# A change to a kernel

A Trainium2 kernel in raw Bass. Each change is traced through the code before it is run; then its result is given, and at the end why.

## The inputs

From the reference program:

~~~python
D_MODEL = 1024
BATCH = 1
SEQ = 512
DEPTH = 1
MEM_LEN = 256
EPS = 1e-6
NEG_INF = -1e30
BIG = 1e30
NSA_HEADS = 16
NSA_GROUPS = 4
NSA_HPG = NSA_HEADS // NSA_GROUPS
NSA_DH = 64
NSA_SCALE = NSA_DH ** -0.5
CMP_BLOCK = 32
CMP_STRIDE = 16
CMP_HIDDEN = 128
SEL_BLOCK = 64
SEL_TOPK = 16
N_LOCAL_FORCED = 2
WINDOW = 512
SEL_QBLOCK = 32
WIN_QBLOCK = 128
ML_HEADS = 4
ML_DH = 128
ML_CHUNK = 64
CONV_WIDTH = 4
MEM_HEADS = 4
MEM_DH = 128
MEM_SCALE = MEM_DH ** -0.5
D_FF = -(-8 * D_MODEL // (3 * 256)) * 256
N_BRANCH = 3
NSA_Q = NSA_HEADS * NSA_DH
NSA_KV = NSA_GROUPS * NSA_DH
ML_W = ML_HEADS * ML_DH
MEM_W = MEM_HEADS * MEM_DH
IN_SPLITS = (NSA_Q, 6 * NSA_KV, 3 * NSA_HEADS, 3 * ML_W, 2 * ML_HEADS, ML_W, MEM_W, N_BRANCH * D_MODEL)
IN_WIDTH = NSA_Q + 6 * NSA_KV + 3 * NSA_HEADS + 3 * ML_W + 2 * ML_HEADS + ML_W + MEM_W + N_BRANCH * D_MODEL
DEPTH_2 = 2
N_MIXERS = 2
POOL_WINDOWS = (2, 4, 8, 16)
N_POOL_GROUPS = len(POOL_WINDOWS)
CONV_KERNEL = 31
LN_EPS = 1e-5
def setup_inputs(seed=0):
    out = dict(first_inputs(seed))
    for name, value in second_inputs(seed + 1).items():
        if name != "x":
            out[name + "_2"] = value
    return out
def setup_inputs(seed=0):
    import zlib
    import numpy as np
    out = dict(_drawn_inputs(seed))
    spreads = {}
    factors = {'cmp_pe_k': 64.0,
     'ml_conv_b': 16.502,
     'g_mem': 4.814,
     'pool_b_2': 5.307,
     'conv_b_pw1_2': 8.0,
     'conv_b_dw_2': 4.986,
     'conv_ln_g_2': 3.067,
     'conv_ln_b_2': 8.0,
     'conv_b_pw2_2': 5.831,
     'cmp_w1_k': 3.752,
     'cmp_w2_k': 3.827,
     'cmp_pe_v': 8.0,
     'ml_head_g': 7.723}
    for name, (base, spread) in spreads.items():
        noise = np.random.default_rng([zlib.crc32(name.encode()), seed]).standard_normal(out[name].shape)
        drawn = base * np.exp(spread * noise) if base else spread * noise
        out[name] = __import__('jax').numpy.asarray(drawn.astype(out[name].dtype))
    for name, factor in factors.items():
        out[name] = (out[name] * factor).astype(out[name].dtype)
    return out
~~~

## The kernel

This version passes the check below. Parts that the changes do not touch are left out, as marked.

~~~python
from contextlib import ExitStack
import numpy as np
import concourse.bass as bass
from concourse import mybir
F32 = mybir.dt.float32
F32R = mybir.dt.float32r
ALU = mybir.AluOpType
ACT = mybir.ActivationFunctionType
AX_X = mybir.AxisListType.X
P = 128
T = 512
D = 1024
KT = D // P
# ... lines 14 to 16 left out
UC = 256
UNIT = KT * UC
# ... lines 19 to 25 stand in the diff
EPS = 1e-6
LN_EPS = 1e-5
TAPS = 31
PAD = TAPS // 2
OUT_T = 112
BLOCKS = [(OUT_T * _b, min(OUT_T, T - OUT_T * _b), min(max(OUT_T * _b - 8, 0), T - P)) for _b in range(5)]
NB = len(BLOCKS)
# ... lines 33 to 42 left out
UNITS = [("mem", 0, UC, "mem_k"), ("mem", 256, UC, "mem_k"), ("mem", 512, UC, "mem_v"), ("mem", 768, UC, "mem_v"),
# ... lines 44 to 51 left out
for _u, (_, _, _, _kind) in enumerate(UNITS):
# ... lines 53 to 57 left out
for _u in UNITS:
# ... lines 59 to 73 left out
PER_FFN = 2 * UP_STEPS + 12
U_FFN = [0] * 5
U_FFN[0] = U_WOUT + 4
U_FFN[1] = U_FFN[0] + PER_FFN
U_POOL = U_FFN[1] + PER_FFN
U_FFN[2] = U_POOL + 2
U_FFN[3] = U_FFN[2] + PER_FFN
U_PW1 = U_FFN[3] + PER_FFN
U_PW2 = U_PW1 + 8
U_FFN[4] = U_PW2 + 4
N_UNITS = U_FFN[4] + PER_FFN
STEPS = [(br, qb, hh) for br in range(2) for qb in reversed(range(TT)) for hh in range(HPG)]
# ... lines 86 to 90 left out
GATE_BANK = (4, 0)
# ... lines 92 to 96 left out
HALF = KT * P
# ... lines 98 to 120 stand in the diff
DVE_TILES, PH_TILES = (0, 2, 4), (1, 3, 5, 6, 7)
# ... lines 122 to 129 left out
HI_POST_MIX, HI_POST_FFN, HI_POOLED, HI_POOL_OUT, HI_CONV_IN, HI_LN, HI_CONV_OUT = (8 * _i for _i in range(7))
# ... lines 131 to 133 left out
class Chain:
    def __init__(self, sem):
        self.sem, self.n, self.made = sem, 0, 0
    def link(self, eng, ins):
        self.step(ins)
        eng.wait_ge(self.sem, self.n)
# ... lines 140 to 143 left out
    def enter(self, i, first, per):
        self.base, self.per, self.made = self.n, per, 0
        self.n = (i - first) * per + self.base
    def leave(self, turns):
        assert self.made == self.per, (self.made, self.per)
        self.n = self.base + turns * self.per
def constants():
# ... lines 151 to 162 left out
    band = np.zeros((P, 4, len(BLOCKS), OUT_T), np.float32)
    for g in range(4):
        w = 2 << g
        for b, (first, n, t0) in enumerate(BLOCKS):
            t = first + np.arange(n)[None, :]
            src = t0 + p[:, None]
# ... lines 169 to 199 left out
def build(nc, A, const_in, invcount_in, out):
    with ExitStack() as ctx:
        def sem(name):
            return ctx.enter_context(nc.semaphore(name))
        base = (nc.sbuf_base + 63) // 64 * 64
        limit = nc.sbuf_usable_end
        def at(name, shape, off, dt=F32):
            n = 4
            for s in shape[1:]:
                n *= s
            assert off + n <= limit, (name, off, n, limit)
            return nc.alloc_sbuf_tensor_at(name, shape, dt, offset=off)
        KB = 1024
# ... lines 213 to 216 left out
        h_hi = at("h_hi", [P, KT, T], H0, F32R)
        h_lo = at("h_lo", [P, KT, T], H0 + 16 * KB, F32R)
        W0 = H0 + 32 * KB
        raw = [at(f"w_raw{s}", [P, UNIT], W0 + 8 * KB * s) for s in range(2)]
        AR = W0 + 48 * KB
# ... lines 222 to 225 left out
        def col(name, j, r=0):
            k = j * NROWS + ROW[name] + r
            return vec[:, k:k + 1]
# ... lines 229 to 310 left out
        ma = [at(f"merge_acc{t}", [P, T], WK + (36 + 2 * t) * KB) for t in range(2)]
# ... lines 312 to 318 stand in the diff
        sq = [at(f"square{t}", [P, T], TL + (6 + 2 * t) * KB + 64) for t in range(2)]
# ... lines 320 to 322 left out
        band = at("pool_band", [P, 4, NB, OUT_T], H0 + 20 * KB)
# ... lines 324 to 339 left out
        o_tok = at("out_tok", [P, TT, D], AR + 20 * KB)
# ... lines 341 to 346 stand in the diff
        mem_in_place = sem("mem_in_place")
        x_in_place = sem("x_in_place")
        rows_in_place = sem("rows_in_place")
        w_landed = [sem("w_landed0"), sem("w_landed1")]
        w_hi_ready = sem("w_hi_ready")
        w_lo_ready = sem("w_lo_ready")
        w_used = sem("w_used")
# ... lines 354 to 362 left out
        start_lo = sem("start_lo")
# ... lines 364 to 377 stand in the diff
        cmp_ab = sem("cmp_ab_ready")
# ... lines 379 to 433 left out
        mg_landed = sem("merge_gates_landed")
# ... lines 435 to 441 stand in the diff
        sq_ready = sem("square_ready")
# ... lines 443 to 449 left out
        x_new = sem("x_updated")
        h_ready = sem("h_ready")
        g_scaled = sem("gate_scaled")
        silu_done = sem("silu_done")
        up_read = sem("up_read")
        hid_ready = sem("hidden_ready")
        inv_landed = sem("inv_count_landed")
# ... lines 457 to 486 left out
        fin_gain = sem("final_gain_in_place")
# ... lines 488 to 490 left out
        fin_rec = sem("final_reciprocal")
# ... lines 492 to 497 stand in the diff
        w_in_t = tiles_of(w_in)
# ... lines 499 to 501 left out
        ffn_in = [tiles_of(A["w_ffn_in"][0])] + [tiles_of(A["ffn_w_in_2"][i, j]) for i in range(2) for j in range(2)]
# ... lines 503 to 506 left out
        x_rows = A["x"][0].rearrange("(t p) d -> p t d", p=P)
# ... lines 508 to 513 stand in the diff
        @block.sync
        def _(sp):
            def load(u2, s, src, k, n):
                if not isinstance(u2, int) or u2 > 0:
                    sp.wait_ge(w_landed[s], 16)
                    sp.wait_ge(w_lo_ready, u2 * 2 + (s - 1))
                sp.dma_start(raw[s][:, 0:k * n].rearrange("p (k c) -> p k c", c=n), src).then_inc(w_landed[s], 16)
            sp.dma_start(cid[:, :], const_in[:, 0:256]).then_inc(const_in_place, 16)
# ... lines 522 to 576 left out
            for n in range(4):
                load((U_WOUT + n) // 2, n % 2, wout_t[:, :, n * UC:(n + 1) * UC], KT, UC)
                if n == 1:
# ... lines 580 to 598 stand in the diff
                if f == 3:
                    def load_phases(half):
                        s = half % PH_SLOTS
                        if half >= PH_SLOTS:
                            sp.wait_ge(ph_half, half - PH_SLOTS + 1)
# ... lines 604 to 623 left out
        def _(act):
            chain = Chain(act_chain_s)
            def high_in_loop(u2, s, slot, n=UNIT):
                act.wait_ge(w_landed[s], u2 * 16 + 16)
                act.wait_ge(w_used, u2 * 2 + (s - 1))
                nc.scalar.activation(w_hi[slot][:, 0:n], raw[s][:, 0:n], ACT.Copy).then_inc(w_hi_ready, 1)
            def high(u):
                s, n = u % 2, WIDTH[u]
                act.wait_ge(w_landed[s], 16 * (u // 2 + 1))
                if NEED[u] > 0:
                    act.wait_ge(w_used, NEED[u])
                nc.scalar.activation(w_hi[SLOT[u]][:, 0:n], raw[s][:, 0:n], ACT.Copy).then_inc(w_hi_ready, 1)
            def high_next(u):
                if u + 1 < N_UNITS:
                    high(u + 1)
# ... lines 639 to 641 left out
            def square(src, t, e, c):
                if c >= 1:
                    act.wait_ge(sq_added, 3 * e + c)
                nc.scalar.activation(sq[t][:, :], src, ACT.Square).then_inc(sq_ready, 1)
# ... lines 646 to 649 left out
            def post_norm(x_base, gain_row):
                for j in range(KT):
                    act.wait_ge(x_new, x_base + j + 1)
                    hi_part(X[:, j, :], j, gain_row(j))
                    x_square(j)
# ... lines 655 to 870 left out
            for n in range(4):
# ... lines 872 to 879 left out
                act.wait_ge(w_used, U_WOUT + n + 1)
                for t in range(2):
                    if t == 1:
                        act.wait_ge(o_ready, 2 * n + 1)
                    square(bank[WOUT_BANK[n] + t][:, :], t, 0, n)
            root_of_sum(1)
            post_norm(0, lambda j: col("g_pre_ffn", j))
# ... lines 887 to 906 stand in the diff
                                         ACT.Copy).then_inc(t_act, 1)
# ... lines 908 to 929 stand in the diff
                    high(U_FFN[1] + 2)
                if f == 2:
                    high(U_FFN[3] + 2)
                if f == 1:
                    keep_tokens(3)
                    act.wait_ge(sumsq, 5)
                    nc.scalar.activation(rs_blk, bank[SUM_BANK][:, 0:NB], ACT.Sqrt, bias=eps, scale=1.0 / D).then_inc(root, 1)
# ... lines 937 to 941 left out
                    def keep_pooled(j):
# ... lines 943 to 949 left out
                        nc.scalar.activation(pool_tmp[q][:, :], bank[4 * (1 - n) + q][:, :], ACT.Identity, bias=pool_bias[:, j:j + 1],
                                             scale=col("pool_scale_2", j)).then_inc(pool_kept, 1)
# ... lines 952 to 1065 left out
        def _(pe):
            def products(s, kt, cols, x, banks, n=T, k0=0, k_all=None, ready=None, w0=0, used=True):
                k_all = kt if k_all is None else k_all
                for k in range(kt):
                    if ready is not None:
                        ready(k)
                    for t, b in enumerate(banks):
                        c = (w0 + k) * cols + t * P
                        wh, wl = w_hi[s][:, c:c + P], w_lo[s][:, c:c + P]
                        xh, xl = x[0][:, k0 + k, 0:n], x[1][:, k0 + k, 0:n]
                        first, last = k0 + k == 0, k0 + k == k_all - 1
                        nc.tensor.matmul(bank[b][:, 0:n], wh, xh, start=first, stop=False)
                        nc.tensor.matmul(bank[b][:, 0:n], wh, xl, start=False, stop=False)
                        ins = nc.tensor.matmul(bank[b][:, 0:n], wl, xh, start=False, stop=last)
                if used:
                    ins.then_inc(w_used, 1)
# ... lines 1082 to 1104 left out
            def sum_early(e):
                pe.wait_ge(sq_added, 3 * e + 3)
                nc.tensor.matmul(bank[SUM_BANK][:, :], ones, ssq[:, :], start=True, stop=False)
# ... lines 1108 to 1116 left out
            def turn_tokens(c):
                pe.wait_ge(o_ready, 16 + 2 * c + 2)
                if c > 0:
                    pe.wait_ge(t_act, 2 * c)
                    pe.wait_ge(t_dve, c)
                for b, (_, _, t0) in enumerate(BLOCKS):
                    for t in range(2):
                        o_ = UC * (b % 2) + P * t
                        ins = nc.tensor.transpose(bank[b // 2][:, o_:o_ + P], X[:, 2 * c + t, t0:t0 + P], ident)
                    if b % 2 == 1 or b == NB - 1:
                        ins.then_inc(t_turned, 1)
            def turn_final(t, tiles):
                for j in tiles:
                    ins = nc.tensor.transpose(bank[4 * (j // 4) + t][:, P * (j % 4):P * (j % 4 + 1)], gx[:, j, t * P:(t + 1) * P], ident)
                return ins
# ... lines 1132 to 1392 left out
            for n in range(4):
# ... lines 1394 to 1410 left out
                ready = (lambda k: pe.wait_ge(mg_split, k + 1)) if n == 0 else None
                products(n % 2, KT, UC, ym, (WOUT_BANK[n], WOUT_BANK[n] + 1), ready=ready)
            pe.wait_ge(x_kept, 8)
            sum_early(0)
# ... lines 1415 to 1434 stand in the diff
                    pe.wait_ge(w_lo_ready, base_ + 1)
                    pe.wait_ge(o_ready, 32)
                    products(SLOT[base_], KT, UC, (h_hi, h_lo), (first_, first_ + 1),
                             ready=lambda k: pe.wait_ge(h_ready, KT * H_EVENT[3] + k + 1))
                    sum_early(3)
                    sum_late(3)
                    pe.wait_ge(w_lo_ready, base_ + 2)
                    products(SLOT[base_ + 1], KT, UC, (h_hi, h_lo), (first_ + 2, first_ + 3))
                else:
                    pe.wait_ge(w_lo_ready, base_ + 2)
                    pair_products((SLOT[base_], SLOT[base_ + 1]), (h_hi, h_lo), (first_, first_ + 2),
# ... lines 1446 to 1476 stand in the diff
                    turn_tokens(3)
# ... lines 1478 to 1511 left out
                if f == 3:
# ... lines 1513 to 1528 left out
                    for n in range(4):
# ... lines 1530 to 1533 left out
                        ready = (lambda k: pe.wait_ge(h_ready, KT * 4 + k + 1)) if n == 0 else None
# ... lines 1535 to 1582 left out
        def _(dve):
            chain = Chain(dve_chain_s)
            v = nc.vector
            def link(ins):
                chain.link(dve, ins)
            def mark(ins, s, n):
                ins.then_inc(s, 1)
                dve.wait_ge(s, n)
# ... lines 1591 to 1601 left out
            def weight_low(slot, s, n, ready):
                dve.wait_ge(w_hi_ready, ready)
                v.tensor_tensor(w_lo[slot][:, 0:n], raw[s][:, 0:n], w_hi[slot][:, 0:n].bitcast(F32), ALU.subtract).then_inc(w_lo_ready, 1)
            def weight_low_of(u):
                weight_low(SLOT[u], u % 2, WIDTH[u], u + 1)
# ... lines 1607 to 1918 left out
            def add_x_squares(f):
# ... lines 1920 to 1922 left out
                v.tensor_tensor(sq8[:, 0, :], sq8[:, 0, :], sq8[:, 1, :], ALU.add).then_inc(x8_sum, 1)
            def low_of(src, gain, j, hi_first, s, n):
                dve.wait_ge(h_hi_s, hi_first + j + 1)
                mark(v.scalar_tensor_tensor(h_lo[:, j, :], src, gain, h_hi[:, j, :].bitcast(F32), ALU.mult, ALU.subtract), s, n)
            def split(src, gain, j, s, n):
                link(v.tensor_scalar(h_hi[:, j, :], src, gain, None, ALU.mult))
                mark(v.scalar_tensor_tensor(h_lo[:, j, :], src, gain, h_hi[:, j, :].bitcast(F32), ALU.mult, ALU.subtract), s, n)
# ... lines 1930 to 1939 stand in the diff
                new_x(0, 0)
# ... lines 1941 to 1948 left out
            for n in range(4):
# ... lines 1950 to 1952 left out
                dve.wait_ge(w_used, U_WOUT + n + 1)
                for t in (1, 0):
                    j = 2 * n + t
                    if t == 0:
                        dve.wait_ge(sq_ready, 2 * n + 1)
                    mark(v.tensor_copy(O[:, j, :], bank[WOUT_BANK[n] + t][:, :]), o_ready, 2 * n + 2 - t)
# ... lines 1959 to 2021 stand in the diff
                                gained = (j,) if c < 3 else ((), (6, 7))[t]
                                for i in gained:
                                    v.tensor_scalar(gx[:, i, :], X[:, i, :], col("final_g_2", i), None, ALU.mult).then_inc(fin_gain, 1)
                            if gain is not None:
                                split(X[:, j, :], col(gain[0], j, gain[1]), j, h_ready, KT * H_EVENT[f + 1] + j + 1)
                    if c < 3:
                        add_squares(f + 1, c)
# ... lines 2029 to 2035 stand in the diff
                    v.tensor_tensor(pool_bias, by_tile[:, :, ROW["pool_b_2"]], by_tile[:, :, ROW["pool_scale_2"]], ALU.mult
                                    ).then_inc(pool_bias_ready, 1)
                    dve.wait_ge(inv_landed, 16)
# ... lines 2039 to 2045 left out
                        v.scalar_tensor_tensor(pooled_x[1][:, j, :], bank[j % 4][:, :], col("norm_g_2", j, 1),
                                               pooled_x[0][:, j, :].bitcast(F32), ALU.mult, ALU.subtract).then_inc(pooled, 1)
# ... lines 2048 to 2078 left out
                            mark(v.scalar_tensor_tensor(tg[j % 2][:, :], X[:, j, :], col("norm_g_2", j, 4), rb[:, :], ALU.mult,
                                                        ALU.mult), conv_in, j + 1)
# ... lines 2081 to 2192 left out
~~~

## The check

Each version is built for the chip and then run in the instruction-level simulator with its race detector on. The run must end, and the outputs must be finite and agree with the reference within bounds. A version can fail by a data race, a semaphore race, a deadlock, NaN or inf, wrong values, a read of memory that it has not written, or a refusal by the build. The simulator fills memory that was never written with NaN and refuses most reads of bytes that still belong to an earlier tile. The race detector takes semaphore waits and drains, with what follows from them, as order. Queue order serves between TensorE's matmuls and transposes, except in the row-tile case below; on another engine it does not order a compute instruction's write after an earlier compute instruction's read, whatever the distance. It also counts as data races, when nothing orders them, two engines on one PSUM bank and 32-partition quadrant, reads included; two matmuls from different row tiles of one tiling mode into one bank and quadrant; and two Pool instructions in which different Q7 cores both read or both write the same 16 partitions, the cores being counted from each operand's start partition. A wait on an engine's compute instruction covers its earlier compute instructions. Most reads of SBUF or PSUM bytes last written under another tensor's name are refused, padding included.

## Change 1, to the kernel above

~~~diff
--- before.py
+++ after.py
@@ -19,7 +19,10 @@
 FF = 2816
 HT = FF // P
 UP_STEPS = FF // UC
-DOWN_K = (8, 8, 6)
+PARTS = ((0, 1, 2), (3, 4, 5, 6), (7, 8, 9, 10))
+PART_AT = (0, 10, 22)
+FAST = 8
+QT = T // 2
 GROUPS, HPG, DH = 4, 4, 64
 NC = (T - 32) // 16 + 1
 NCP = NC + 1
@@ -98,23 +101,40 @@
 GATE_UNIT = (0, 0, 1, 1, 2, 3)
 FIRST_UP = tuple(_u + 1 for _u in U_FFN)
 THIRD = tuple(U_FFN[2] if _u == FIRST_UP[2] else _u for _u in FIRST_UP)
+def gate_unit(f, i):
+    p = 0 if i < 3 else 1 if i < 7 else 2
+    return U_FFN[f] + PART_AT[p] + 2 * (i - PARTS[p][0])
+def down_unit(f, p, c):
+    return U_FFN[f] + PART_AT[p] + 2 * len(PARTS[p]) + c
+QUADS = {gate_unit(_f, _i) for _f in range(5) for _i in range(3, UP_STEPS)}
+IN_THIRD = {_u + 1 for _u in QUADS} | {down_unit(_f, _p, 3) for _f in range(5) for _p in range(2)}
 SLOT, NEED, WIDTH = [], [], []
-_flip, _last = 0, {}
+_next, _last = 0, {}
 for _u in range(N_UNITS):
-    _s = 2 if _u in THIRD else (_u + _flip) % 2
-    NEED.append(max(_last.get(_s, -1) + 1, _u - 2 if _s == 2 else 0))
+    WIDTH.append(UNIT)
+    if _u in QUADS:
+        _s = None
+        NEED.append(max(_last[0], _last[1]) + 1)
+        _last[0] = _last[1] = _u
+    elif _u in THIRD or _u in IN_THIRD:
+        _s = 2
+        NEED.append(max(_last.get(2, -1) + 1, _u - 2 if _u in THIRD else 0))
+        _last[2] = _u
+    else:
+        _s = _next
+        _next ^= 1
+        NEED.append(_last.get(_s, -1) + 1)
+        _last[_s] = _u
     SLOT.append(_s)
-    WIDTH.append(UNIT)
-    _flip ^= _s == 2
-    _last[_s] = _u
 for _f in range(5):
     for _c in range(4):
-        WIDTH[U_FFN[_f] + 2 * UP_STEPS + 3 * _c + 2] = DOWN_K[2] * UC
+        WIDTH[down_unit(_f, 0, _c)] = 2 * len(PARTS[0]) * UC
 for _n in range(2):
     WIDTH[U_POOL + _n] = 4 * UC
 for _u, _unit in enumerate(UNITS):
     WIDTH[_u] = KT * _unit[2]
 FIRST_BANK, SUM_BANK = 4, 3
+Q_PLACE = ((0, 0), (1, 0), (0, 1), (5, 0), (5, 1), (1, 1), (4, 0))
 WOUT_BANK = (6, 0, 6, 0)
 BRANCHES = (1, 2, 0)
 TURN_BANK = (2, 3, 4, 5)
@@ -312,7 +332,15 @@
         X = at("x", [P, KT, T], AR)
         x_tok2 = at("x_tok_again", [P, TT, D], AR + 16 * KB)
         O = at("o", [P, KT, T], H0)
-        hid = [at("hid_hi", [P, HT, T], AR + 16 * KB, F32R), at("hid_lo", [P, HT, T], AR + 60 * KB, F32R)]
+        hid = [at("hid_hi", [P, KT, T], AR + 16 * KB, F32R), at("hid_lo", [P, KT, T], AR + 40 * KB, F32R)]
+        q_hi = at("quarters_hi", [P, 7, KT // 2, P], W0 + 16 * KB, F32R)
+        q_lo = at("quarters_lo", [P, 7, KT // 2, P], W0 + 32 * KB, F32R)
+        x_sum = at("x_sums", [P, 4, KT // 2, QT], AR + 72 * KB)
+        x_sum_hi = at("x_sums_hi", [P, 4, KT // 2, QT], AR + 56 * KB, F32R)
+        x_sum_lo = at("x_sums_lo", [P, 4, KT // 2, QT], AR + 72 * KB, F32R)
+        x_first = at("x_first_half_gained", [P, KT // 2, T], AR + 88 * KB)
+        w_sum = at("weight_sums", [P, 4, KT // 2, P], AR + 88 * KB)
+        kept = at("products_kept", [P, 2, QT], AR + 96 * KB)
         TL = AR + 104 * KB
         rb = at("rstd", [P, T], TL)
         tg = [at(f"gate_tmp{t}", [P, T], TL + (2 + 2 * t) * KB) for t in range(2)]
@@ -341,6 +369,7 @@
         bank = [ctx.enter_context(nc.psum_tensor(f"bank{i}", [P, T], F32)) for i in range(8)]
         k_scratch = nc.dram_tensor("k_scratch", [2, 2, 2 * P, T], F32, kind="Internal").ap()
         q_scratch = nc.dram_tensor("q_scratch", [GROUPS, P, HPG * T], F32, kind="Internal").ap()
+        x_scratch = nc.dram_tensor("x_scratch", [P, KT * T], F32, kind="Internal").ap()
         g_scratch = nc.dram_tensor("gate_scratch", [GATE_TILES * GROUPS, P, T], F32, kind="Internal").ap()
         const_in_place = sem("const_in_place")
         mask_in_place = sem("mask_in_place")
@@ -364,14 +393,14 @@
         evac_act = sem("evac_act")
         evac_dve = sem("evac_dve")
         mem_s = sem("mem_scores_ready")
-        mem_m = sem("mem_max_ready")
-        mem_e = sem("mem_exp_done")
-        mem_p = sem("mem_prob_ready")
-        mem_t = sem("mem_prob_turned")
-        mem_ta = sem("mem_probT_act")
-        mem_td = sem("mem_probT_dve")
+        mem_m = sem("mem_max_ready_then_part_of_down_read")
+        mem_e = sem("mem_exp_done_then_weight_quarters_high")
+        mem_p = sem("mem_prob_ready_then_weight_sums_made")
+        mem_t = sem("mem_prob_turned_then_quarter_product_made")
+        mem_ta = sem("mem_probT_act_then_x_quarters_act")
+        mem_td = sem("mem_probT_dve_then_x_sums_made")
         mem_o = sem("mem_out_ready")
-        mem_yh = sem("mem_y_hi")
+        mem_yh = sem("mem_y_hi_then_quarter_product_copied")
         mem_y = sem("mem_y_ready")
         w1_landed = sem("w1_landed")
         w2_landed = sem("w2_landed")
@@ -435,7 +464,7 @@
         mg_gate = sem("merge_gate_ready")
         mg_used = sem("merge_gate_used")
         mg_split = sem("merged_ready")
-        x_again = sem("x_tok_again_landed")
+        x_again = sem("x_tok_again_landed_then_x_moved")
         x_turned = sem("x_turned")
         x_kept = sem("x_turned_kept")
         o_ready = sem("tile_evacuated")
@@ -492,6 +521,14 @@
         fin_ya = sem("final_ready_act")
         fin_yd = sem("final_ready_dve")
         stored = sem("out_stored")
+        qp_made, MADE = mem_t, 4
+        copied, COPIED = mem_yh, 4
+        x_act, X_ACT = mem_ta, 4
+        quarter_hi, QUARTER_HI = mem_e, 4
+        w_summed, W_SUMMED = mem_p, 4
+        x_summed, X_SUMMED = mem_td, 4
+        part_read, PART_READ = mem_m, 4
+        x_moved, X_MOVED = x_again, 16
         w_in = A["w_in"][0]
         w_mem = A["w_mem_kv"][0]
         tiles_of = lambda w: w.rearrange("(k p) c -> p k c", p=P)
@@ -508,6 +545,9 @@
         NEXT = [("post", ("norm_g_2", 0)), ("half", None), ("half", ("norm_g_2", 3)), ("half", None), ("last", None)]
         H_EVENT = [0, 1, 2, 3, 5]
         R_EVENT = [2, 4, 6, 7, 10]
+        GAIN_OF = [("g_pre_ffn", 0), ("norm_g_2", 0), ("norm_g_2", 2), ("norm_g_2", 3), ("norm_g_2", 5)]
+        def quarter(s, n, k):
+            return raw[s][:, :].rearrange("p (k c) -> p k c", c=UC)[:, 4 * k:4 * k + 4, P * n:P * (n + 1)]
         DOWN_SUM = [1, 3, 5, 7, 8]
         X8_SUM = {0: 0, 1: 1, 2: 2, 4: 3}
         block = ctx.enter_context(nc.Block())
@@ -580,19 +620,26 @@
                     sp.wait_ge(w_used, U_WOUT)
                     sp.dma_start(x_tok2[:, :, :], x_rows).then_inc(x_again, 16)
             for f in range(5):
-                with sp.Fori(0, UP_STEPS) as i:
-                    load(i + U_FFN[f] // 2, 0, ffn_in[f][:, :, bass.ds(i * UC, UC)], KT, UC)
-                    load(i + U_FFN[f] // 2, 1, ffn_in[f][:, :, bass.ds(i * UC + FF, UC)], KT, UC)
-                u = U_FFN[f] + 2 * UP_STEPS
-                for c in range(4):
-                    if f == 1 and c == 1:
-                        sp.wait_ge(w_used, U_FFN[1] + 2 * UP_STEPS)
-                        sp.dma_start(band[:, :, :, :].rearrange("p g b t -> p (g b t)"), invcount_in).then_inc(inv_landed, 16)
-                    k0 = 0
-                    for k in DOWN_K:
+                for p, steps in enumerate(PARTS):
+                    for i in steps:
+                        u = gate_unit(f, i)
+                        load(u // 2, u % 2, ffn_in[f][:, :, i * UC:(i + 1) * UC], KT, UC)
+                        u += 1
+                        load(u // 2, u % 2, ffn_in[f][:, :, FF + i * UC:FF + (i + 1) * UC], KT, UC)
+                        if f == 0 and i == 1:
+                            sp.wait_ge(x_new, KT)
+                            sp.dma_start(x_scratch, X[:, :, :].rearrange("p k t -> p (k t)")).then_inc(x_moved, 16)
+                    for c in range(4):
+                        if f == 1 and p == 2 and c == 1:
+                            sp.wait_ge(w_used, down_unit(f, p, 0))
+                            sp.dma_start(band[:, :, :, :].rearrange("p g b t -> p (g b t)"), invcount_in).then_inc(inv_landed, 16)
+                        u = down_unit(f, p, c)
+                        k0, k = 2 * steps[0], 2 * len(steps)
                         load(u // 2, u % 2, ffn_dn[f][:, k0:k0 + k, c * UC:(c + 1) * UC], k, UC)
-                        k0 += k
-                        u += 1
+                if f == 0:
+                    sp.wait_ge(x_moved, X_MOVED + 16)
+                    sp.wait_ge(w_used, down_unit(0, 2, 0))
+                    sp.dma_start(O[:, :, :].rearrange("p k t -> p (k t)"), x_scratch).then_inc(x_moved, 16)
                 if f == 1:
                     for n in range(2):
                         load((U_POOL + n) // 2, n, pool_t[:, 4 * n:4 * n + 4, :], 4, UC)
@@ -887,20 +934,61 @@
             high(U_FFN[0] + 2)
             for f in range(5):
                 event = R_EVENT[f] if f < 4 else 9
-                slot = SLOT[U_FFN[f] + 2]
-                def silu(n):
-                    for t in range(2):
-                        act.wait_ge(g_scaled, n + (t + 1))
+                def silu(n, tiles=(0, 1)):
+                    for m, t in enumerate(tiles):
+                        act.wait_ge(g_scaled, n + m + 1)
                         nc.scalar.activation(tg[t][:, :], tg[t][:, :], ACT.Silu).then_inc(silu_done, 1)
+                def quarters_high(u):
+                    act.wait_ge(w_landed[u % 2], 16 * (u // 2 + 1))
+                    act.wait_ge(w_used, NEED[u])
+                    first = raw[u % 2][:, :].rearrange("p (k c) -> p k c", c=UC)[:, :, 0:P]
+                    nc.scalar.activation(q_hi[:, 0:2, :, :].rearrange("p q k c -> p (q k) c"), first, ACT.Copy).then_inc(quarter_hi, 1)
+                    nc.scalar.activation(q_hi[:, 2, :, :], quarter(u % 2, 1, 1), ACT.Copy).then_inc(quarter_hi, 1)
+                def sums_high(s):
+                    act.wait_ge(w_summed, W_SUMMED + 3 * s + 3)
+                    nc.scalar.activation(q_hi[:, 3:7, :, :], w_sum[:, :, :, :], ACT.Copy).then_inc(w_hi_ready, 1)
+                def fast_step(i):
+                    s, u = FAST * f + i - 3, gate_unit(f, i)
+                    high(u + 1)
+                    act.wait_ge(qp_made, MADE + 6 * s + 1)
+                    nc.scalar.activation(kept[:, 0, :], bank[0][:, 0:QT], ACT.Copy).then_inc(copied, 1)
+                    if u + 2 in QUADS:
+                        quarters_high(u + 2)
+                    silu(2 * UP_STEPS * f + 2 * i, (1, 0))
+                    if u + 2 in QUADS:
+                        sums_high(s + 1)
+                    else:
+                        high(u + 2)
+                def down_part(p):
+                    for c in range(4):
+                        u = down_unit(f, p, c)
+                        if c < 3:
+                            high(u + 1)
+                        else:
+                            quarters_high(u + 1)
+                            sums_high(FAST * f + (0, 4)[p])
+                        if p == 0 and c == 0:
+                            for k in range(4):
+                                nc.scalar.activation(x_first[:, k, :], X[:, k, :], ACT.Copy, scale=col(GAIN_OF[f][0], k, GAIN_OF[f][1])
+                                                     ).then_inc(x_act, 1)
+                        if p == 0 and c == 1:
+                            act.wait_ge(x_summed, X_SUMMED + 20 * f + 16)
+                            for m in range(4):
+                                nc.scalar.activation(x_sum_hi[:, m, :, :], x_sum[:, m, :, :], ACT.Copy).then_inc(x_act, 1)
                 high(U_FFN[f] + 3)
                 root_of_sum(event)
                 silu(2 * UP_STEPS * f)
                 silu(2 * UP_STEPS * f + 2)
                 high(U_FFN[f] + 4)
-                with act.Fori(2, UP_STEPS) as i:
-                    high_in_loop(i + U_FFN[f] // 2, 1, 1 - slot)
-                    silu(i * 2 + 2 * UP_STEPS * f)
-                    high_in_loop(i + (U_FFN[f] // 2 + 1), 0, slot)
+                high(U_FFN[f] + 5)
+                silu(2 * UP_STEPS * f + 4)
+                high(U_FFN[f] + 6)
+                down_part(0)
+                for i in PARTS[1]:
+                    fast_step(i)
+                down_part(1)
+                for i in PARTS[2]:
+                    fast_step(i)
                 def keep_tokens(c):
                     act.wait_ge(t_turned, 3 * c + 1)
                     nc.scalar.activation(x_by_t[:, 0:2, UC * c:UC * (c + 1)], bank[0][:, :].rearrange("p (b n) -> p b n", n=UC),
@@ -908,22 +996,17 @@
                     act.wait_ge(t_turned, 3 * c + 3)
                     nc.scalar.activation(x_by_t[:, 4, UC * c:UC * (c + 1)], bank[2][:, 0:UC], ACT.Copy).then_inc(t_act, 1)
                 for c in range(4):
-                    u = U_FFN[f] + 2 * UP_STEPS + 3 * c
-                    for m in range(3):
-                        high_next(u + m)
+                    u = down_unit(f, 2, c)
+                    high_next(u)
                     if f == 1 and c >= 1:
                         keep_tokens(c - 1)
                     if c == 3 and f in (0, 2):
                         high(FIRST_UP[f + 1])
                     if f == 4 and c == 0:
                         nc.scalar.activation(stat[:, 40:41], eps, ACT.Sqrt)
-                    post = NEXT[f][0] == "post"
-                    if post:
-                        act.wait_ge(w_used, u + 3)
                     for t in range(2):
-                            if not post or t == 1:
-                                act.wait_ge(o_ready, 8 + 8 * f + 2 * c + (1 if post else t + 1))
-                            square(bank[4 + 2 * (c % 2) + t][:, :] if post else X[:, 2 * c + t, :], t, f + 1, c)
+                        act.wait_ge(o_ready, 8 + 8 * f + 2 * c + t + 1)
+                        square(X[:, 2 * c + t, :], t, f + 1, c)
                 if f == 0:
                     root_of_sum(3)
                     post_norm(KT, lambda j: col("norm_g_2", j, 0))
@@ -1415,20 +1498,78 @@
             sum_late(0)
             for f in range(5):
                 base_, first_ = U_FFN[f], FIRST_BANK
-                slots = (SLOT[base_ + 2], 1 - SLOT[base_ + 2])
                 def up(i, gate_free=True):
-                    u = i * 2 + base_
+                    u = gate_unit(f, i)
                     n = i * 2 + 2 * UP_STEPS * f
                     pe.wait_ge(w_lo_ready, u + 1)
                     if gate_free:
                         pe.wait_ge(g_scaled, n)
-                    products(slots[0], KT, UC, (h_hi, h_lo), (0, 1))
+                    products(SLOT[u], KT, UC, (h_hi, h_lo), (0, 1))
                     pe.wait_ge(w_lo_ready, u + 2)
                     if gate_free:
                         pe.wait_ge(up_read, n)
                     else:
                         pe.wait_ge(root, R_EVENT[f])
-                    products(slots[1], KT, UC, (h_hi, h_lo), (2, 3))
+                    products(SLOT[u + 1], KT, UC, (h_hi, h_lo), (2, 3))
+                def quarter_product(p, q, x):
+                    b, half = Q_PLACE[p - 1]
+                    out_ = bank[b][:, QT * half:QT * (half + 1)]
+                    for k in range(KT // 2):
+                        xh, xl = x[0][:, k, :], x[1][:, k, :]
+                        nc.tensor.matmul(out_, q_hi[:, q, k, :], xh, start=k == 0, stop=False)
+                        nc.tensor.matmul(out_, q_hi[:, q, k, :], xl, start=False, stop=False)
+                        ins = nc.tensor.matmul(out_, q_lo[:, q, k, :], xh, start=False, stop=k == KT // 2 - 1)
+                    return ins
+                def x_quarter(k, t):
+                    return tuple(x[:, 4 * k:4 * k + 4, QT * t:QT * (t + 1)] for x in (h_hi, h_lo))
+                def x_sums(m):
+                    return x_sum_hi[:, m, :, :], x_sum_lo[:, m, :, :]
+                def fast_step(i):
+                    s, u, n = FAST * f + i - 3, gate_unit(f, i), 2 * i + 2 * UP_STEPS * f
+                    pe.wait_ge(w_lo_ready, u + 1)
+                    pe.wait_ge(g_scaled, n)
+                    if i == 3:
+                        pe.wait_ge(x_summed, X_SUMMED + 20 * f + 20)
+                    quarter_product(1, 0, x_quarter(0, 0)).then_inc(qp_made, 1)
+                    quarter_product(2, 1, x_quarter(1, 0)).then_inc(qp_made, 1)
+                    quarter_product(6, 5, x_sums(1)).then_inc(qp_made, 1)
+                    if i in (3, 7):
+                        pe.wait_ge(part_read, PART_READ + 16 * f + (6 if i == 3 else 14))
+                    quarter_product(7, 4, x_sums(2)).then_inc(qp_made, 1)
+                    quarter_product(5, 3, x_sums(0)).then_inc(qp_made, 1)
+                    quarter_product(4, 2, x_sums(3)).then_inc(qp_made, 1)
+                    pe.wait_ge(copied, COPIED + s + 1)
+                    quarter_product(3, 6, x_quarter(1, 1)).then_inc(w_used, 1)
+                    pe.wait_ge(w_lo_ready, u + 2)
+                    pe.wait_ge(up_read, n)
+                    products(SLOT[u + 1], KT, UC, (h_hi, h_lo), (2, 3))
+                def down_column(p, c):
+                    u, k_part = down_unit(f, p, c), 2 * len(PARTS[p])
+                    pe.wait_ge(w_lo_ready, u + 1)
+                    if p > 0 and c == 0:
+                        pe.wait_ge(g_scaled, 2 * UP_STEPS * f + 2 * PARTS[p][-1] + 2)
+                    if p == 0 and c < 2:
+                        pe.wait_ge(up_read, 2 * UP_STEPS * f + 2)
+                    elif c < 2:
+                        pe.wait_ge(part_read, PART_READ + 16 * f + 8 * (p - 1) + 2 * c + 6)
+                    elif p < 2:
+                        pe.wait_ge(part_read, PART_READ + 16 * f + 8 * p + 2 * c - 2)
+                    else:
+                        pe.wait_ge(o_ready, 8 + 8 * f + 2 * c - 2)
+                    def before(k):
+                        if c == 0:
+                            pe.wait_ge(hid_ready, HT * f + 2 * PARTS[p][0] + k + 1)
+                        if p < 2 or k != 5:
+                            return
+                        if f == 1 and c >= 1:
+                            turn_tokens(c - 1)
+                        if f == 4 and c >= 1:
+                            pe.wait_ge(fin_gain, 2 * c)
+                            for t in range(3 if c < 3 else 2):
+                                turn_final(t, (2 * c - 2, 2 * c - 1))
+                        if f in (0, 3) and c == 3:
+                            sum_early(f + 1)
+                    products(SLOT[u], k_part, UC, hid, (4 + 2 * (c % 2), 5 + 2 * (c % 2)), ready=before)
                 if f == 2:
                     pe.wait_ge(pool_kept, 4)
                 if f == 3:
@@ -1446,31 +1587,13 @@
                                   lambda k: pe.wait_ge(h_ready, KT * H_EVENT[f] + k + 1))
                     sum_of_x(f)
                 up(1, False)
-                with pe.Fori(2, UP_STEPS) as i:
-                    up(i)
-                for c in range(4):
-                    k0 = 0
-                    for m, k in enumerate(DOWN_K):
-                        u = U_FFN[f] + 2 * UP_STEPS + 3 * c + m
-                        pe.wait_ge(w_lo_ready, u + 1)
-                        if m == 0:
-                            if c >= 2:
-                                pe.wait_ge(o_ready, 8 + 8 * f + 2 * (c - 1))
-                                if NEXT[f][0] == "post":
-                                    pe.wait_ge(sq_ready, 8 * (f + 1) + 2 * (c - 1))
-                            else:
-                                pe.wait_ge(up_read, 2 * UP_STEPS * f + 2)
-                        if f == 1 and c >= 1 and m == 2:
-                            turn_tokens(c - 1)
-                        if f == 4 and c >= 1 and m == 2:
-                            pe.wait_ge(fin_gain, 2 * c)
-                            for t in range(3 if c < 3 else 2):
-                                turn_final(t, (2 * c - 2, 2 * c - 1))
-                        if f in (0, 3) and c == 3 and m == 2:
-                            sum_early(f + 1)
-                        ready = (lambda kk: pe.wait_ge(hid_ready, HT * f + k0 + kk + 1)) if c == 0 else None
-                        products(SLOT[u], k, UC, hid, (4 + 2 * (c % 2), 5 + 2 * (c % 2)), k0=k0, k_all=HT, ready=ready)
-                        k0 += k
+                up(2)
+                for p in range(3):
+                    if p > 0:
+                        for i in PARTS[p]:
+                            fast_step(i)
+                    for c in range(4):
+                        down_column(p, c)
                 if f in (0, 3):
                     sum_late(f + 1)
                 if f == 1:
@@ -1930,10 +2053,10 @@
             def reciprocal_root(n):
                 dve.wait_ge(root, n)
                 mark(v.reciprocal(rb[:, :], rb[:, :]), rstd, n)
-            def post_norm(name, x_base, r, hi_first, gain_row, event):
+            def post_norm(name, x_base, r, hi_first, gain_row, event, y):
                 def new_x(j, part):
                     if part == 0:
-                        link(v.scalar_tensor_tensor(O[:, j, :], O[:, j, :], col(name, j), rb[:, :], ALU.mult, ALU.mult))
+                        link(v.scalar_tensor_tensor(y[:, j, :], y[:, j, :], col(name, j), rb[:, :], ALU.mult, ALU.mult))
                     else:
                         mark(v.tensor_tensor(X[:, j, :], O[:, j, :], X[:, j, :], ALU.add), x_new, x_base + j + 1)
                 reciprocal_root(r)
@@ -1959,63 +2082,162 @@
                 if n < 3:
                     add_squares(0, n)
             dve.wait_ge(x_kept, 8)
-            post_norm("g_post_mix", 0, 1, HI_POST_MIX, lambda j: col("g_pre_ffn", j), 0)
+            post_norm("g_post_mix", 0, 1, HI_POST_MIX, lambda j: col("g_pre_ffn", j), 0, O)
             for f in range(5):
-                slot = SLOT[U_FFN[f] + 2]
-                def up(i, first=False, low_made=False):
-                    u = i * 2 + U_FFN[f]
-                    n = i * 2 + 2 * UP_STEPS * f
-                    b = FIRST_BANK if first else 0
-                    if not low_made:
-                        weight_low(1 - slot, 1, UNIT, u + 2)
+                def up_units(i):
+                    u, n = gate_unit(f, i), 2 * i + 2 * UP_STEPS * f
+                    dve.wait_ge(w_used, u + 2)
+                    for t in range(2):
+                        mark(v.tensor_tensor(tg[t][:, :], tg[t][:, :], bank[(FIRST_BANK if i == 0 else 0) + 2 + t][:, :], ALU.mult),
+                             up_read, n + t + 1)
+                        j = 2 * (i - (0 if i < 3 else 3 if i < 7 else 7)) + t
+                        link(v.tensor_scalar(hid[0][:, j, :], tg[t][:, :], 1.0, None, ALU.mult))
+                        mark(v.tensor_tensor(hid[1][:, j, :], tg[t][:, :], hid[0][:, j, :].bitcast(F32), ALU.subtract), hid_ready, n + t + 1)
+                def scale_again(i):
+                    for m, t in enumerate((0, 1) if i < 3 else (1, 0)):
+                        dve.wait_ge(silu_done, 2 * i + 2 * UP_STEPS * f + m + 1)
+                        link(v.tensor_tensor(tg[t][:, :], tg[t][:, :], rb[:, :], ALU.mult))
+                def up(i):
+                    u = gate_unit(f, i)
+                    if i == 2:
+                        weight_low_of(u + 1)
                     dve.wait_ge(w_used, u + 1)
                     for t in range(2):
-                        v.tensor_tensor(tg[t][:, :], bank[b + t][:, :], rb[:, :], ALU.mult).then_inc(g_scaled, 1)
-                    for t in range(2):
-                        dve.wait_ge(silu_done, n + (t + 1))
-                        link(v.tensor_tensor(tg[t][:, :], tg[t][:, :], rb[:, :], ALU.mult))
-                    if not first:
-                        weight_low(slot, 0, UNIT, u + 3)
-                    dve.wait_ge(w_used, u + 2)
-                    for t in range(2):
-                        mark(v.tensor_tensor(tg[t][:, :], tg[t][:, :], bank[b + 2 + t][:, :], ALU.mult), up_read, n + (t + 1))
-                        hh = hid[0][:, bass.ds(i * 2 + t, 1), :].rearrange("p a n -> p (a n)")
-                        hl = hid[1][:, bass.ds(i * 2 + t, 1), :].rearrange("p a n -> p (a n)")
-                        link(v.tensor_scalar(hh, tg[t][:, :], 1.0, None, ALU.mult))
-                        mark(v.tensor_tensor(hl, tg[t][:, :], hh.bitcast(F32), ALU.subtract), hid_ready, n + (t + 1))
+                        v.tensor_tensor(tg[t][:, :], bank[(FIRST_BANK if i == 0 else 0) + t][:, :], rb[:, :], ALU.mult).then_inc(g_scaled, 1)
+                    scale_again(i)
+                    if i > 0:
+                        weight_low_of(u + 2)
+                    up_units(i)
+                def weight_sums(u, s):
+                    dve.wait_ge(w_landed[u % 2], 16 * (u // 2 + 1))
+                    a11, a12, a21, a22 = (quarter(u % 2, n, k) for n in range(2) for k in range(2))
+                    s1, s3, s2, s4 = (w_sum[:, m, :, :] for m in range(4))
+                    v.tensor_tensor(s1, a21, a22, ALU.subtract).then_inc(w_summed, 1)
+                    v.tensor_tensor(s3, a21, a11, ALU.subtract)
+                    dve.wait_ge(w_summed, W_SUMMED + 3 * s + 1)
+                    v.tensor_tensor(s2, a11, s1, ALU.subtract).then_inc(w_summed, 1)
+                    dve.wait_ge(w_summed, W_SUMMED + 3 * s + 2)
+                    v.tensor_tensor(s4, a12, s2, ALU.subtract).then_inc(w_summed, 1)
+                def quarters_low(u, s):
+                    dve.wait_ge(quarter_hi, QUARTER_HI + 2 * s + 1)
+                    first = raw[u % 2][:, :].rearrange("p (k c) -> p k c", c=UC)[:, :, 0:P]
+                    v.tensor_tensor(q_lo[:, 0:2, :, :].rearrange("p q k c -> p (q k) c"), first,
+                                    q_hi[:, 0:2, :, :].rearrange("p q k c -> p (q k) c").bitcast(F32), ALU.subtract)
+                    dve.wait_ge(quarter_hi, QUARTER_HI + 2 * s + 2)
+                    v.tensor_tensor(q_lo[:, 2, :, :], quarter(u % 2, 1, 1), q_hi[:, 2, :, :].bitcast(F32), ALU.subtract)
+                def sums_low(u):
+                    dve.wait_ge(w_hi_ready, u + 1)
+                    v.tensor_tensor(q_lo[:, 3:7, :, :], w_sum[:, :, :, :], q_hi[:, 3:7, :, :].bitcast(F32), ALU.subtract).then_inc(w_lo_ready, 1)
+                def place(p):
+                    b, half = Q_PLACE[p - 1]
+                    return bank[b][:, QT * half:QT * (half + 1)]
+                def twice(a):
+                    return a.unsqueeze(1).to_broadcast([P, 2, QT])
+                def halves(a):
+                    return a.rearrange("p (h n) -> p h n", n=QT)
+                def scale_gate(t):
+                    v.tensor_tensor(tg[t][:, :], tg[t][:, :], rb[:, :], ALU.mult).then_inc(g_scaled, 1)
+                def fast_step(i):
+                    s, u = FAST * f + i - 3, gate_unit(f, i)
+                    weight_low_of(u + 1)
+                    if u + 2 in QUADS:
+                        weight_sums(u + 2, s + 1)
+                    dve.wait_ge(copied, COPIED + s + 1)
+                    dve.wait_ge(qp_made, MADE + 6 * s + 3)
+                    link(v.tensor_tensor(halves(tg[0][:, :]), twice(kept[:, 0, :]), halves(bank[1][:, :]), ALU.add))
+                    dve.wait_ge(qp_made, MADE + 6 * s + 4)
+                    link(v.tensor_tensor(kept[:, 1, :], tg[0][:, QT:T], place(7), ALU.add))
+                    dve.wait_ge(qp_made, MADE + 6 * s + 6)
+                    link(v.tensor_tensor(halves(tg[1][:, :]), twice(kept[:, 1, :]), halves(bank[5][:, :]), ALU.add))
+                    scale_gate(1)
+                    link(v.tensor_tensor(tg[0][:, QT:T], tg[0][:, QT:T], place(5), ALU.add))
+                    dve.wait_ge(w_used, u + 1)
+                    link(v.tensor_tensor(tg[0][:, QT:T], tg[0][:, QT:T], place(3), ALU.add))
+                    scale_gate(0)
+                    if u + 2 in QUADS:
+                        quarters_low(u + 2, s + 1)
+                        scale_again(i)
+                        sums_low(u + 2)
+                    else:
+                        weight_low_of(u + 2)
+                        scale_again(i)
+                    up_units(i)
+                def x_sums_of(k):
+                    name, r = GAIN_OF[f]
+                    n = X_SUMMED + 20 * f + 4 * k
+                    g = col(name, 4 + k, r)
+                    dve.wait_ge(x_act, X_ACT + 8 * f + k + 1)
+                    t1, t2, t3, t4 = (x_sum[:, m, k, :] for m in range(4))
+                    v.scalar_tensor_tensor(t1, X[:, k, QT:T], col(name, k, r), x_first[:, k, 0:QT], ALU.mult, ALU.subtract).then_inc(x_summed, 1)
+                    v.scalar_tensor_tensor(t3, X[:, 4 + k, QT:T], g, x_first[:, k, QT:T], ALU.mult, ALU.add).then_inc(x_summed, 1)
+                    dve.wait_ge(x_summed, n + 1)
+                    v.scalar_tensor_tensor(t2, X[:, 4 + k, QT:T], g, t1, ALU.mult, ALU.add).then_inc(x_summed, 1)
+                    dve.wait_ge(x_summed, n + 3)
+                    v.scalar_tensor_tensor(t4, X[:, 4 + k, 0:QT], g, t2, ALU.mult, ALU.subtract).then_inc(x_summed, 1)
+                def down_part(p):
+                    for c in range(4):
+                        u = down_unit(f, p, c)
+                        if c < 3:
+                            weight_low_of(u + 1)
+                        else:
+                            s = FAST * f + (0, 4)[p]
+                            weight_sums(u + 1, s)
+                            quarters_low(u + 1, s)
+                            sums_low(u + 1)
+                        if p == 0 and c < 2:
+                            x_sums_of(2 * c)
+                            x_sums_of(2 * c + 1)
+                        if p == 0 and c == 2:
+                            for m in range(4):
+                                dve.wait_ge(x_act, X_ACT + 8 * f + 4 + m + 1)
+                                v.tensor_tensor(x_sum_lo[:, m, :, :], x_sum[:, m, :, :], x_sum_hi[:, m, :, :].bitcast(F32), ALU.subtract
+                                                ).then_inc(x_summed, 1)
+                        if f == 0 and p == 0 and c == 0:
+                            dve.wait_ge(x_moved, X_MOVED + 16)
+                        dve.wait_ge(w_used, u + 1)
+                        for t in range(2):
+                            j = 2 * c + t
+                            src = bank[4 + 2 * (c % 2) + t][:, :]
+                            if f > 0:
+                                ins = v.scalar_tensor_tensor(X[:, j, :], src, 0.5, X[:, j, :], ALU.mult, ALU.add)
+                            elif p == 0:
+                                ins = v.tensor_copy(X[:, j, :], src)
+                            else:
+                                ins = v.tensor_tensor(X[:, j, :], src, X[:, j, :], ALU.add)
+                            ins.then_inc(part_read, 1)
                 if f in X8_SUM:
                     add_x_squares(f)
                 weight_low_of(U_FFN[f] + 2)
                 weight_low_of(U_FFN[f] + 3)
                 reciprocal_root(R_EVENT[f])
-                up(0, True, True)
-                up(1, False, True)
-                with dve.Fori(2, UP_STEPS) as i:
-                    chain.enter(i, 2, 4)
-                    up(i)
-                chain.leave(UP_STEPS - 2)
+                up(0)
+                up(1)
+                up(2)
+                down_part(0)
+                for i in PARTS[1]:
+                    fast_step(i)
+                down_part(1)
+                for i in PARTS[2]:
+                    fast_step(i)
                 kind, gain = NEXT[f]
                 def keep_tokens(c):
                     dve.wait_ge(t_turned, 3 * c + 2)
                     v.tensor_copy(x_by_t[:, 2:4, UC * c:UC * (c + 1)], bank[1][:, :].rearrange("p (b n) -> p b n", n=UC)).then_inc(t_dve, 1)
                 for c in range(4):
-                    u = U_FFN[f] + 2 * UP_STEPS + 3 * c
-                    for m in range(3):
-                        if u + m + 1 < N_UNITS:
-                            weight_low_of(u + m + 1)
+                    u = down_unit(f, 2, c)
+                    if u + 1 < N_UNITS:
+                        weight_low_of(u + 1)
                     if c == 3 and f in (0, 2):
                         weight_low_of(FIRST_UP[f + 1])
                     if f == 1 and c >= 1:
                         keep_tokens(c - 1)
-                    dve.wait_ge(w_used, u + 3)
-                    for t in (1, 0) if kind == "post" else (0, 1):
+                    dve.wait_ge(w_used, u + 1)
+                    for t in range(2):
                         j = 2 * c + t
                         src = bank[4 + 2 * (c % 2) + t][:, :]
                         n = 8 + 8 * f + j + 1
                         if kind == "post":
-                            if t == 0:
-                                dve.wait_ge(sq_ready, 8 * (f + 1) + 2 * c + 1)
-                            mark(v.tensor_copy(O[:, j, :], src), o_ready, 8 + 8 * f + 2 * c + 2 - t)
+                            mark(v.tensor_tensor(X[:, j, :], src, X[:, j, :], ALU.add), o_ready, n)
                         else:
                             mark(v.scalar_tensor_tensor(X[:, j, :], src, 0.5, X[:, j, :], ALU.mult, ALU.add), o_ready, n)
                             if f == 4:
@@ -2029,7 +2251,8 @@
                     if f == 1 and c == 3:
                         add_last_squares()
                 if f == 0:
-                    post_norm("g_post_ffn", KT, 3, HI_POST_FFN, lambda j: col("norm_g_2", j, 0), 1)
+                    dve.wait_ge(x_moved, X_MOVED + 32)
+                    post_norm("g_post_ffn", KT, 3, HI_POST_FFN, lambda j: col("norm_g_2", j, 0), 1, X)
                 if f == 1:
                     keep_tokens(3)
                     by_tile = vec[:, 0:KT * NROWS].rearrange("p (j r) -> p j r", r=NROWS)
~~~

### Trace

1. Hunks in order.
 - Constants: `DOWN_K` goes; `PARTS`, `PART_AT`, `FAST=8`, `QT=256` come.
 - Slot tables: `gate_unit`, `down_unit`, `QUADS`, `IN_THIRD`, new `SLOT/NEED/WIDTH`, `Q_PLACE`.
 - SBUF: `hid` shrinks to 8 tiles; `q_hi`, `q_lo`, `x_sum`, `x_sum_hi`, `x_sum_lo`, `x_first`, `w_sum`, `kept` are added.
 - DRAM `x_scratch`; mem semaphores renamed and reused from base 4, `x_again` from 16.
 - SP: part-wise loads, X saved to DRAM and brought back into `O`.
 - ACT: `quarters_high`, `sums_high`, `fast_step`, `down_part`; squares read X.
 - PE: seven quarter products, `down_column`.
 - DVE: sums, combination, `part_read`; `post_norm` takes `y`.

2. Indices. Part sizes are 3·2+4=10, 4·2+4=12 and 12, so `PART_AT` is 0, 10, 22 and the total is 34 = `PER_FFN` (22+12). Gate units keep even offsets, so `load(u // 2, u % 2, ...)` agrees with `raw[u % 2]`. Before the first third-slot unit `_next` toggles per unit, so slots equal u%2 as before; `products(n % 2, ...)` in the wout loop still fits.

3. Bytes, from AR: `hid_hi` 16–32, `hid_lo` 40–56, `x_sum_hi` 56–72, `x_sum` and `x_sum_lo` 72–88, `x_first` and `w_sum` 88–96, `kept` 96–98, TL at 104 KB. `q_hi` is 14 KB at W0+16 and `q_lo` 14 KB at W0+32, over what appear to be slots 0 and 1. The places of `w_hi[2]` and `w_lo[2]` are in left-out lines; the free 32–40 KB gap suggests one. This stays open.

4. Is the seven-product algebra right? Weights: `s1=a21-a22`, `s3=a21-a11`, `s2=a11-s1`, `s4=a12-s2`. Inputs: t1=b12-b11, t2=b22+t1, t3=b22+b12, t4=b21-t2. This is Winograd's form with the second contraction half negated on both sides; the products keep positive signs, with p4 = a22·t4 added. `w_sum` order is s1,s3,s2,s4, so q3..q6 are those. Calls: (6,5,x_sums(1)) = s2·t2; (7,4,2) = s3·t3; (5,3,0) = s1·t1; (4,2,3) = a22·t4; (3,6) = s4·b22. All match.

5. Combination: tg0 = p1 + (p2|p6), giving C11 and U2. `kept[:,1]` = U2+p7 = U3; tg1 = U3+(p4|p5), C21 and C22; tg0's right half gains p5 and p3, C12. The values are right, and each DVE operation has one PSUM input, as the Trainium skill's PSUM page demands.

6. PSUM bits. p1 and p3 share bank 0, p2 and p6 bank 1, p5 and p4 bank 5. A `start` clears the bits of the whole bank; each group ends before the other starts, and data stays (the PSUM page). No sum is lost.

7. PSUM collisions. ACT copies bank 0 after `qp_made` 4+6s+1, and PE writes p3 only after `copied` 4+s+1. DVE reads bank 1 after +3, bank 4 after +4, bank 5 after +6, and p3 after `w_used` u+1. The next step's p1 waits `g_scaled` n, after all those reads. At i=3, p7 and p5 wait `part_read` 4+16f+6, which is column 2's two reads of banks 4 and 5; at i=7, 14. Down at p=1, c=0 waits `g_scaled` through i=6; c=1 waits part_read 8; c=2 waits 10. For p=2: 14, 16, then `o_ready`. No pair is left open.

8. Counts per f: `x_summed` 16+4=20, `x_act` 4+4=8, `part_read` 16, `qp_made` 6 per step, quarter_hi 2, w_summed 3. Waits use 20f, 8f, 16f, 6s, 2s, 3s with s = 8f+i-3, so i=7 gives s=8f+4, which is `(0, 4)[p]`. The bases 4 depend on left-out mem code.

9. Weight buffers. `quarters_high(u+2)` waits `NEED` = u+1, the quad's `w_used`; DVE writes `q_lo` after `w_used` u+1 too. `sums_high` waits w_summed. The raw buffer is reloaded only at `w_lo_ready` u+1, which `sums_low` raises last, itself after ACT's reads. `w_sum` is rewritten after `sums_low` of the previous quad, followed by marked DVE waits in `up_units`. Ordered.

10. Deadlock inside `fast_step`? ACT: high(u+1), copy, quarters_high, silu, sums_high. DVE: low(u+1), weight sums, combination, quarters_low, scale_again, sums_low, up_units. Quarter highs need only `w_used` u+1, which needs `copied`. On the last step DVE's `weight_low_of(u + 2)` precedes scale_again; ACT's silu needs only g_scaled, already raised, and then `high(u+2)` runs with NEED u+1. No cycle closes. In the opening, ACT high(U+4) needs unit U+2 used and high(U+5) needs U+3, both available by then.

11. X in place during part 0. Column 0 writes X[0], X[1], after x_sums of k=0,1 read X[0],X[1],X[4],X[5]; column 1 writes 2,3 after k=2,3. The wait on n+3 covers t1 and t3 reads. The last t4 reads X[7], written at c=3; c=2's x_act wait follows ACT's wait on 16 sums. ACT's `x_first` reads precede through x_act k+1. Later parts re-read X after marked DVE waits, so same-engine staleness does not arise.

12. In-place `x_sum_lo[m]` over `x_sum[m]`: ACT's read is covered by x_act 8f+4+m+1. The name rule holds, because each tile is written as `x_sum` before its next read. `w_sum` over `x_first` likewise; t1 and t3 reads are waited for before c=3.

13. First FFN's X. SP saves X after `x_new` 8, raising `x_moved` to 32; DVE waits 32 before overwriting X. SP then waits 32 and `w_used` down_unit(0,2,0), so all PE reads of `h_hi` are over, and loads `O` to 48; DVE waits 48. `new_x` scales X (holding y) and adds O. ACT's new `h_hi[:, j]` waits x_new j, after O[j] was read. Only the x_again base 16 counts, and its single earlier DMA is printed.

14. Removed waits: PE's `sq_ready` guarded ACT's reads of banks 4–7. Now ACT reads X, and DVE changes X next only after the root of the finished sum. The bank guard is rightly replaced by o_ready. `down_column` visits k=5 in part 2 (8 tiles), so turn_tokens and sum_early still run.

15. `hid` reuse: `up_units(3)` waits `w_used` u+2, beyond part 0's last down. hid_ready per f is 22, the wait 22f+2·first+k+1 fits.

16. Weighing. No fault is shown. The riskiest new access is the quarter products' use of banks 4 and 5 between down parts, closed by `part_read` 6 and 14 and by `g_scaled` before the next down. The third slot's address and the mem semaphore bases remain unseen. The forecast is a pass.

Verdict before the run: it passes the check (chance of passing: 73 in 100).

### Result

The version passed the check. It also gave the right result on a Trainium2 chip.

## Why change 1 passed

A near version failed with a data race:

~~~text
PsumBankConflict: PSUM bank conflict (core 0): Activation READ(bank0) and the earlier PE WRITE(bank0) both use PSUM bank 0, partitions 0-31, and nothing orders them: the earlier instruction is PE instruction #4561 and engine Activation is only synchronized with PE instructions through #4543.
Prior Instruction I-7310 :  PE Matmult out=[dt.float32@bank0_set+256:[[512, 128], [1, 256]]] in=[dt.float32r@h_hi_52_set+2560:[[4096, 128], [1, 256]], dt.float32r@quarters_lo_155_set+640:[[3584, 128], [1, 128]]] start_tensor_calc=False stop_tensor_calc=False tile_size=(128, 128) tile_position=(0, 0) 
[cut]
~~~

From that version to this one (the hunks that bear on the fault; 5 others are left out):

~~~diff
--- before.py
+++ after.py
@@ -135,4 +135,5 @@
     WIDTH[_u] = KT * _unit[2]
 FIRST_BANK, SUM_BANK = 4, 3
+Q_PLACE = ((0, 0), (1, 0), (0, 1), (5, 0), (5, 1), (1, 1), (4, 0))
 WOUT_BANK = (6, 0, 6, 0)
 BRANCHES = (1, 2, 0)
@@ -950,10 +951,9 @@
                     s, u = FAST * f + i - 3, gate_unit(f, i)
                     high(u + 1)
-                    for m, (a, n) in enumerate(((0, 1), (2, 2), (0, 4), (3, 5))):
-                        act.wait_ge(qp_made, MADE + 6 * s + n)
-                        nc.scalar.activation(kept[:, m, :], bank[a // 2][:, QT * (a % 2):QT * (a % 2 + 1)], ACT.Copy).then_inc(copied, 1)
+                    act.wait_ge(qp_made, MADE + 6 * s + 1)
+                    nc.scalar.activation(kept[:, 0, :], bank[0][:, 0:QT], ACT.Copy).then_inc(copied, 1)
                     if u + 2 in QUADS:
                         quarters_high(u + 2)
-                    silu(2 * UP_STEPS * f + 2 * i)
+                    silu(2 * UP_STEPS * f + 2 * i, (1, 0))
                     if u + 2 in QUADS:
                         sums_high(s + 1)
@@ -1512,9 +1512,10 @@
                         pe.wait_ge(root, R_EVENT[f])
                     products(SLOT[u + 1], KT, UC, (h_hi, h_lo), (2, 3))
-                def quarter_product(q, x, a, start):
-                    out_ = bank[a // 2][:, QT * (a % 2):QT * (a % 2 + 1)]
+                def quarter_product(p, q, x):
+                    b, half = Q_PLACE[p - 1]
+                    out_ = bank[b][:, QT * half:QT * (half + 1)]
                     for k in range(KT // 2):
                         xh, xl = x[0][:, k, :], x[1][:, k, :]
-                        nc.tensor.matmul(out_, q_hi[:, q, k, :], xh, start=start and k == 0, stop=False)
+                        nc.tensor.matmul(out_, q_hi[:, q, k, :], xh, start=k == 0, stop=False)
                         nc.tensor.matmul(out_, q_hi[:, q, k, :], xl, start=False, stop=False)
                         ins = nc.tensor.matmul(out_, q_lo[:, q, k, :], xh, start=False, stop=k == KT // 2 - 1)
@@ -1530,14 +1531,14 @@
                     if i == 3:
                         pe.wait_ge(x_summed, X_SUMMED + 20 * f + 20)
-                    quarter_product(0, x_quarter(0, 0), 0, True).then_inc(qp_made, 1)
-                    quarter_product(3, x_sums(0), 2, True).then_inc(qp_made, 1)
-                    quarter_product(1, x_quarter(1, 0), 1, True).then_inc(qp_made, 1)
-                    pe.wait_ge(copied, COPIED + 4 * s + 1)
-                    quarter_product(5, x_sums(1), 0, False).then_inc(qp_made, 1)
-                    quarter_product(2, x_sums(3), 3, True).then_inc(qp_made, 1)
-                    pe.wait_ge(copied, COPIED + 4 * s + 2)
-                    quarter_product(6, x_quarter(1, 1), 2, False).then_inc(qp_made, 1)
-                    pe.wait_ge(copied, COPIED + 4 * s + 3)
-                    quarter_product(4, x_sums(2), 0, False).then_inc(w_used, 1)
+                    quarter_product(1, 0, x_quarter(0, 0)).then_inc(qp_made, 1)
+                    quarter_product(2, 1, x_quarter(1, 0)).then_inc(qp_made, 1)
+                    quarter_product(6, 5, x_sums(1)).then_inc(qp_made, 1)
+                    if i in (3, 7):
+                        pe.wait_ge(part_read, PART_READ + 16 * f + (6 if i == 3 else 14))
+                    quarter_product(7, 4, x_sums(2)).then_inc(qp_made, 1)
+                    quarter_product(5, 3, x_sums(0)).then_inc(qp_made, 1)
+                    quarter_product(4, 2, x_sums(3)).then_inc(qp_made, 1)
+                    pe.wait_ge(copied, COPIED + s + 1)
+                    quarter_product(3, 6, x_quarter(1, 1)).then_inc(w_used, 1)
                     pe.wait_ge(w_lo_ready, u + 2)
                     pe.wait_ge(up_read, n)
@@ -2136,18 +2141,18 @@
                     s, u = FAST * f + i - 3, gate_unit(f, i)
                     weight_low_of(u + 1)
-                    dve.wait_ge(qp_made, MADE + 6 * s + 3)
-                    dve.wait_ge(copied, COPIED + 4 * s + 1)
-                    join(0, 0, 0, 1)
                     if u + 2 in QUADS:
                         weight_sums(u + 2, s + 1)
+                    dve.wait_ge(copied, COPIED + s + 1)
+                    dve.wait_ge(qp_made, MADE + 6 * s + 3)
+                    link(v.tensor_tensor(halves(tg[0][:, :]), twice(kept[:, 0, :]), halves(bank[1][:, :]), ALU.add))
+                    dve.wait_ge(qp_made, MADE + 6 * s + 4)
+                    link(v.tensor_tensor(kept[:, 1, :], tg[0][:, QT:T], place(7), ALU.add))
                     dve.wait_ge(qp_made, MADE + 6 * s + 6)
-                    dve.wait_ge(copied, COPIED + 4 * s + 3)
-                    join(0, 1, 2, 2)
+                    link(v.tensor_tensor(halves(tg[1][:, :]), twice(kept[:, 1, :]), halves(bank[5][:, :]), ALU.add))
+                    scale_gate(1)
+                    link(v.tensor_tensor(tg[0][:, QT:T], tg[0][:, QT:T], place(5), ALU.add))
+                    dve.wait_ge(w_used, u + 1)
+                    link(v.tensor_tensor(tg[0][:, QT:T], tg[0][:, QT:T], place(3), ALU.add))
                     scale_gate(0)
-                    dve.wait_ge(w_used, u + 1)
-                    dve.wait_ge(copied, COPIED + 4 * s + 4)
-                    join(1, 0, 3, 0)
-                    join(1, 1, 1, 0)
-                    scale_gate(1)
                     if u + 2 in QUADS:
                         quarters_low(u + 2, s + 1)
~~~

The weakest place is bank 0, whose two halves hold p1 and p3. ACT copies p1 from `bank[0][:, 0:QT]` after `MADE + 6 * s + 1`. From then until the copy is done, PE's p2, p6, p7, p5 and p4 go to banks 1, 4 and 5. p3 returns to bank 0 only behind `pe.wait_ge(copied, COPIED + s + 1)`. DVE reads p3 after `w_used` u+1, and the next p1 waits for `g_scaled`, raised last by `scale_gate(0)` after that read. Banks 1 and 5 are read only after both of their products are made (+3 and +6).

The near version put its third product, `quarter_product(1, x_quarter(1, 0), 1, True)`, in bank 0's second half with no wait, while ACT copied the first half. The message fits: output +256, `h_hi` +2560 (tile 5), `quarters_lo` +640 (q=1, k=1). With ACT's wait at #4543, twelve matmuls for the second product and six for this one give #4561.

The deciding rule is in the check's statement, the message and the Trainium skill's PSUM page: bank and quadrant count, not addresses, so disjoint columns still collide. The new version also ran correctly on a chip; no chip run of the near one is shown, so its harm is unshown, though the PSUM page says such a pair is a hardware error.

The trace in hindsight. The forecast was right. Step 7 decided it: it covers bank 0 by `copied` and `g_scaled`, though step 16 ranks banks 4 and 5 as riskiest.

Step 9: "followed by marked DVE waits in `up_units`" is false for the first quad of parts 1 and 2: after `down_part`'s `sums_low`, `fast_step` calls `weight_sums` with no `up_units` between. What orders it is `w_landed`, since SP's load of that unit waits for `w_lo_ready` u+1.

Step 10: "Quarter highs need only `w_used` u+1" is false: `quarters_high` also waits for `w_landed`.

Steps 3 and 8 rested on left-out lines, the third slot's place and the bases of 4; step 13 took the earlier `x_again` DMA to be single. The pass settles these as far as the checker goes.

To carry over. When products are packed two to a PSUM bank, check each engine's read of one half against every PE write to the other half, and find the wait that separates them, because disjoint columns of one bank and quadrant still collide.
